# A change to a kernel

A Trainium2 kernel in Tile for eight cores. Each change is traced through the code before it is run; then its result is given, and at the end why.

## The inputs

From the reference program:

~~~python
D_MODEL = 1024
BATCH = 1
SEQ = 256
DEPTH = 1
GRID_W = 64
CTX_LEN = 256
N_HEADS = 8
N_KV_HEADS = 2
Q_PER_KV = N_HEADS // N_KV_HEADS
HEAD_DIM = 64
ATTN_WIDTH = N_HEADS * HEAD_DIM
KV_WIDTH = N_KV_HEADS * HEAD_DIM
WINDOW = 128
ATTN_BLOCK = 128
SGU_HEADS = 8
SGU_HEAD_DIM = 64
SGU_WIDTH = SGU_HEADS * SGU_HEAD_DIM
SGU_CHUNK = 128
MIX_WIDTH = ATTN_WIDTH + SGU_WIDTH
KV_START = ATTN_WIDTH
KV_END = ATTN_WIDTH + 2 * KV_WIDTH
IN_WIDTH = KV_END + 2 * SGU_WIDTH
N_EXPERTS = 32
TOP_K = 4
D_FF_EXPERT = 1024
SWIGLU_LIMIT = 7.0
SWIGLU_ALPHA = 1.702
MOE_BLOCK = 256
ROPE_THETA = 10000.0
EPS = 1e-6
N_MOD = 6
kernel_name = "hybrid_swa_sgu_moe_dit_block"
_drawn_inputs = setup_float32
def setup_float32(seed: int = 0) -> dict:
    key = jax.random.key(0)
    ks = jax.random.split(key, 27)
    f32 = jnp.float32
    def nrm(k, shape, scale):
        return jax.random.normal(k, shape, f32) * scale
    def gain(k, shape):
        return 1.0 + 0.02 * jax.random.normal(k, shape, f32)
    L = DEPTH
    return {
        "x": nrm(ks[0], (BATCH, SEQ, D_MODEL), 1.0),
        "c": nrm(ks[1], (BATCH, D_MODEL), 1.0),
        "ctx": nrm(ks[2], (BATCH, CTX_LEN, D_MODEL), 1.0),
        "c_ctx": nrm(ks[3], (D_MODEL,), 1.0),
        "w_ada": nrm(ks[4], (L, D_MODEL, N_MOD * D_MODEL), 0.5 * D_MODEL ** -0.5),
        "b_ada": nrm(ks[5], (L, N_MOD * D_MODEL), 0.02),
        "g_pre_mix": gain(ks[6], (L, D_MODEL)),
        "g_post_mix": gain(ks[7], (L, D_MODEL)),
        "g_pre_ffn": gain(ks[8], (L, D_MODEL)),
        "g_post_ffn": gain(ks[9], (L, D_MODEL)),
        "w_in": nrm(ks[10], (L, D_MODEL, IN_WIDTH), D_MODEL ** -0.5),
        "b_in": nrm(ks[11], (L, IN_WIDTH), 0.02),
        "attn_sink": nrm(ks[12], (L, N_HEADS), 0.5),
        "sgu_ln_g": gain(ks[13], (L, SGU_WIDTH)),
        "sgu_ln_b": nrm(ks[14], (L, SGU_WIDTH), 0.02),
        "sgu_w": nrm(ks[15], (L, SGU_HEADS, SGU_CHUNK, SGU_CHUNK), SGU_CHUNK ** -0.5),
        "sgu_b": gain(ks[16], (L, SGU_HEADS, SGU_CHUNK)),
        "g_attn_out": gain(ks[17], (L, ATTN_WIDTH)),
        "g_sgu_out": gain(ks[18], (L, SGU_WIDTH)),
        "w_out": nrm(ks[19], (L, MIX_WIDTH, D_MODEL), MIX_WIDTH ** -0.5),
        "b_out": nrm(ks[20], (L, D_MODEL), 0.02),
        "w_router": nrm(ks[21], (L, D_MODEL, N_EXPERTS), D_MODEL ** -0.5),
        "b_router": nrm(ks[22], (L, N_EXPERTS), 0.01),
        "w_gate_up": nrm(ks[23], (L, N_EXPERTS, D_MODEL, 2 * D_FF_EXPERT), D_MODEL ** -0.5),
        "b_gate_up": nrm(ks[24], (L, N_EXPERTS, 2 * D_FF_EXPERT), 0.02),
        "w_down": nrm(ks[25], (L, N_EXPERTS, D_FF_EXPERT, D_MODEL), D_FF_EXPERT ** -0.5),
        "b_down": nrm(ks[26], (L, N_EXPERTS, D_MODEL), 0.02),
    }
def setup_float32(seed=0):
    import zlib
    import numpy as np
    out = dict(_drawn_inputs(seed))
    spreads = {}
    factors = {'g_pre_mix': 3.45,
     'g_post_mix': 3.133,
     'g_post_ffn': 8.0,
     'attn_sink': 8.0,
     'sgu_ln_g': 5.034,
     'sgu_ln_b': 4.182,
     'sgu_b': 8.0,
     'g_attn_out': 6.46,
     'g_sgu_out': 4.519,
     'b_out': 4.286,
     'b_router': 3.298,
     'b_gate_up': 8.0,
     'b_down': 8.0}
    for name, (base, spread) in spreads.items():
        noise = np.random.default_rng([zlib.crc32(name.encode()), seed]).standard_normal(out[name].shape)
        drawn = base * np.exp(spread * noise) if base else spread * noise
        out[name] = jnp.asarray(drawn.astype(out[name].dtype))
    for name, factor in factors.items():
        out[name] = (out[name] * factor).astype(out[name].dtype)
    return out
def setup_inputs():
    return {k: jnp.asarray(v).astype(jnp.bfloat16) for k, v in setup_float32(0).items()}
~~~

## The kernel

This version passes the check below. Parts that the changes do not touch are left out, as marked.

~~~python
import numpy as np
import ml_dtypes
from contextlib import ExitStack
import concourse.bass as bass
import concourse.tile as tile
from concourse import mybir
BF = mybir.dt.bfloat16
F32 = mybir.dt.float32
F32R = mybir.dt.float32r
ACT = mybir.ActivationFunctionType
ALU = mybir.AluOpType
AX = mybir.AxisListType
ET = mybir.EngineType
PSUM = bass.MemoryType.PSUM
GROUPS = [list(range(8))]
ALL8 = ("core_a", "core_b", "hbm")
EPS = 1e-6
C = 128
NW = 14
NPRE = 32
def input_shard_spec():
    return {
        "sgu_w": (None, ALL8, None, None),
        "sgu_b": (None, ALL8, None),
        "sgu_ln_g": (None, ALL8),
        "sgu_ln_b": (None, ALL8),
        "attn_sink": (None, ALL8),
        "w_gate_up": (None, ALL8, None, None),
        "b_gate_up": (None, ALL8, None),
        "w_down": (None, ALL8, None, None),
        "b_down": (None, ALL8, None),
    }
def f32_consts():
    n = np.arange(256)
    inv = (10000.0 ** (-np.arange(16, dtype=np.float32) / 16)).astype(np.float32)
    ar = (n // 64).astype(np.float32)[:, None] * inv
    ac = (n % 64).astype(np.float32)[:, None] * inv
    cos = np.concatenate([np.cos(ar), np.cos(ar), np.cos(ac), np.cos(ac)], 1)
    sin = np.concatenate([-np.sin(ar), np.sin(ar), -np.sin(ac), np.sin(ac)], 1)
    tab = np.stack([cos, sin], 0).astype(np.float32)
    return tab.reshape(2, 2, 128, 64).transpose(2, 0, 1, 3).reshape(128, 256).copy()
def row_consts():
    r = np.zeros((32, 8 * 128 + 256 + 5), np.float32)
    for a in range(4):
        for half in range(2):
            for j in range(4):
                c = 128 * (2 * a + half) + 32 * j
                r[8 * a + 2 * j + half, c:c + 32] = 1
    r[0:4, 1024:1152] = [[1], [0], [1], [0]]
    r[0:4, 1152:1280] = [[0], [1], [0], [1]]
    r[16:24, 1280] = 1
    r[:, 1281:1285] = np.arange(32)[:, None] % 4 == np.arange(4)[None, :]
    return r.astype(ml_dtypes.bfloat16)
def bf_consts():
    p = np.arange(128)
    m0 = np.where(p[None, :] > p[:, None], -1e30, 0.0)
    m1 = np.where(p[None, :] < p[:, None], -1e30, 0.0)
    lstrict = (p[:, None] < p[None, :]).astype(np.float32)
    iota = np.broadcast_to(p[None, :], (128, 128))
    sel32 = (p[:, None] % 32 == p[None, :] % 32).astype(np.float32)
    bsel = np.zeros((128, 128))
    for j in range(4):
        bsel[j, 32 * j:32 * j + 32] = 1
    return np.concatenate([m0, m1, lstrict, iota, sel32, bsel], 1).astype(ml_dtypes.bfloat16)
def kernel(tc, ins, outs):
    nc = tc.nc
    out = outs[0]
    V, S, G, T = nc.vector, nc.scalar, nc.gpsimd, nc.tensor
    pid = nc.partition_id()
# ... lines 70 to 72 left out
    with ExitStack() as es:
        cp = es.enter_context(tc.tile_pool(name="cp", bufs=1))
        wp = es.enter_context(tc.tile_pool(name="wp", bufs=1))
        es.enter_context(tc.manual_schedule(engines={ET.PE, ET.DVE, ET.Activation, ET.SP}))
        def wunit(name, dt=BF):
            return wp.tile([128, 4096 if dt is BF else 2048], dt, tag="w", bufs=NW, name=name)
        def W(shape, dt, name):
            return cp.tile(shape, dt, name=name)
# ... lines 81 to 89 left out
        def wload(dst, src, depth=4, after=None):
            i = nc.sync.dma_start(dst, src)
            deps = [winst[-depth]] if len(winst) >= depth else []
            for d in deps + ([after] if after is not None else []):
                tc.add_manual_dep(i.ins, d.ins.name,
                                  mybir.DependencyInfo(mybir.DependencyClass.Sync, mybir.DependencyReason.DATA),
                                  reason="bound the loads in flight")
            winst.append(i)
        for m in range(2):
            wload(wadaA[:, 4 * m:4 * m + 4, :], wa_src[:, 4 * m:4 * m + 4, bass.ds(pid * 256, 256)], depth=3)
        xin = wunit("xin")[:].rearrange("p (t d) -> p t d", t=4)
        wload(xin[:, 0:2, :], ins["x"][0].rearrange("(t p) d -> p t d", p=128), depth=3)
        badar = W([1, 768], BF, "badar")
        nc.scalar.dma_start(badar[:, 0:256], ins["b_ada"][:, bass.ds(pid * 256, 256)])
        nc.scalar.dma_start(badar[:, 256:768], ins["b_ada"][:, bass.ds(2048 + pid * 512, 512)])
        vrow = W([1, 1953], BF, "vrow")
        nc.scalar.dma_start(vrow[:, 0:1792], ins["b_in"][:])
        rowsB = W([81, 128], BF, "rowsB")
        nc.scalar.dma_start(rowsB[0:8, :], ins["g_pre_mix"][0].rearrange("(q p) -> q p", p=128))
        win = wunit("win")[:, 0:2560].rearrange("p (k n) -> p k n", k=8)
        w_in = ins["w_in"][0].rearrange("(k p) n -> p k n", p=128)
        kvh = pid // 4
        offs = [pid * 64, 512 + kvh * 64, 640 + kvh * 64, 768 + pid * 64, 1280 + pid * 64]
        for i in range(5):
            wload(win[:, :, 64 * i:64 * i + 64], w_in[:, :, bass.ds(offs[i], 64)], depth=3)
        wload(xin[:, 2:4, :], ins["ctx"][0].rearrange("(t p) d -> p t d", p=128), depth=3)
        bcst = W([128, 768], BF, "bcst")
        nc.sync.dma_start(bcst[:], bc_d[:])
# ... lines 118 to 122 left out
        for m in range(4):
            wload(wadaB[:, 2 * m:2 * m + 2, :], wa_src[:, 2 * m:2 * m + 2, bass.ds(2048 + pid * 512, 512)], depth=3)
        mask = [bcst[:, 0:128], bcst[:, 128:256]]
        lstrict, iota, sel32b, bsel = (bcst[:, 128 * i:128 * i + 128] for i in (2, 3, 4, 5))
        identb = W([128, 128], BF, "identb")
        G.memset(identb[:], 1.0)
        G.affine_select(identb[:], identb[:], pattern=[[-1, 128]], compare_op=ALU.is_equal, fill=0.0, base=0, channel_multiplier=1)
        onesb = W([128, 512], BF, "onesb")
# ... lines 131 to 137 left out
        V.memset(grow[:], 1.0)
        def gl_(dst, src):
            nc.gpsimd.dma_start(dst, src)
        gl_(vrow[:, 1792:1856], ins["sgu_ln_g"][:])
        gl_(vrow[:, 1856:1920], ins["sgu_ln_b"][:])
        gl_(vrow[:, 1920:1921], ins["attn_sink"][:])
        gl_(vrow[:, 1921:1953], ins["b_router"][:])
        wsg = W([128, 128], BF, "wsg")
        xmid = W([128, 256], F32, "xmid")
        A2 = W([128, 256], F32, "A2")
        hall = W([128, 2, 1024], BF, "hall")
        gall_ = W([128, 2, 32], BF, "gall_")
        colB = W([128, 81], F32, "colB")
        sel32 = W([128, 128], F32, "sel32")
        identf = W([128, 128], F32, "identf")
        bdn = W([4, 1024], BF, "bdn")
        wrt = W([128, 8, 32], BF, "wrt")
        xown = W([32, 1024], BF, "xown")
        borow = W([4, 256], BF, "borow")
# ... lines 157 to 165 left out
        for q in range(2):
            for half, off in ((0, 0), (64, 512)):
                for z in range(2):
                    r0 = off + 256 * q + 128 * z
# ... lines 170 to 175 left out
        pp = pes.enter_context(tc.tile_pool(name="pp", bufs=1))
        def P_(shape, dt, name):
            return pp.tile(shape, dt, name=name)
# ... lines 179 to 191 left out
        with tc.tile_pool(name="psA", bufs=1, space=PSUM) as ps:
            def small(name, dt=F32, n=512):
                return ps.tile([128, n], dt, tag="s", bufs=1, name=name)
            pdum = ps.tile([128, 512], F32, name="pdum")
            def keep_warm(n):
                for _ in range(n):
                    T.matmul(pdum[:], onesb[:, 0:128], onesb[:], start=True, stop=True)
# ... lines 199 to 213 left out
            pmA = small("pmA")
            with tc.collective(replica_groups=GROUPS, shared_outs=[mA_[:]], sems=1) as cc:
                (recv,) = cc.sems
                T.matmul(pmA[0:4, 0:256], hi4[:], badar[:, 0:256], start=True, stop=False)
                for k in range(8):
                    T.matmul(pmA[0:4, 0:256], cl[:, k, :], wadaA[:, k, :], start=False, stop=k == 7)
                V.tensor_copy(msA[:], pmA[0:4, 0:256])
                cc.remote_dma_broadcast_einops(mA_[:], msA[:], remote_sem=recv, repeat="R m (a f) -> S (R a) m f", sizes={"a": 2})
                cc.wait_inc(recv, 16, acquire=[mA_[:]])
            gl_(wsg[:], ins["sgu_w"][0, 0])
            gl_(rowsB[8:16, 0:64], ins["g_attn_out"][0].rearrange("(h c) -> h c", c=64))
            gl_(rowsB[8:16, 64:128], ins["g_sgu_out"][0].rearrange("(h c) -> h c", c=64))
            gl_(rowsB[80:81, :], ins["sgu_b"][0])
            gl_(rowsB[16:80, :], ins["b_gate_up"][0].rearrange("e (c p) -> (e c) p", p=128))
            pB = small("pB", BF, 1024)
            T.transpose(pB[:, 0:8], rowsB[0:8, :], identb[0:8, 0:8])
            gpre = P_([128, 8], F32, "gpre")
            V.tensor_copy(gpre[:], pB[:, 0:8])
            sq = P_([128, 1024], BF, "sq")
            ss = P_([128, 4], F32, "ss")
# ... lines 234 to 236 left out
            def xtrans(m):
                pt = ps.tile([128, 2048], BF, tag="x", bufs=2, name=f"pt{m}")
                for t in range(2):
                    for k in range(8):
                        o = 1024 * t + 128 * k
                        T.transpose(pt[:, o:o + 128], xin[:, 2 * m + t, 128 * k:128 * k + 128], identb[:])
                return pt[:].rearrange("p (t k n) -> p t k n", t=2, k=8)
            def xsq(t):
                S.activation(sq[:], xin[:, t, :], ACT.Square, accum_out=ss[:, t:t + 1])
            def rs_(t0):
                V.tensor_scalar(rst[:, t0:t0 + 2], ss[:, t0:t0 + 2], 1.0 / 1024, EPS, op0=ALU.mult, op1=ALU.add)
                G.tensor_tensor(rstd[:, t0:t0 + 2], rst[:, t0:t0 + 2], mh[:, 0:2], op=ALU.pow)
# ... lines 249 to 272 left out
            pq = [ps.tile([128, 512], F32, name=f"pq{t}") for t in range(2)]
            c4 = P_([4, 320], F32, "c4")
            def hl_x(k):
                if k % 2:
                    S.mul(hh[0][:, 0, k, :], xTb[:, k, :], aS[:, 1, k:k + 1])
                else:
                    V.tensor_scalar_mul(hh[0][:, 0, k, :], xTb[:, k, :], aS[:, 1, k:k + 1])
                V.scalar_tensor_tensor(hh[0][:, 1, k, :], xTb[:, k, :], aS[:, 1, k:k + 1], hh[0][:, 0, k, :], op0=ALU.mult, op1=ALU.subtract)
            def hl_c(k):
                if k in (0, 4):
                    V.tensor_scalar_mul(hh[1][:, 0, k, :], xTc[:, k, :], aS[:, 0, k:k + 1])
                else:
                    S.mul(hh[1][:, 0, k, :], xTc[:, k, :], aS[:, 0, k:k + 1])
                V.scalar_tensor_tensor(hh[1][:, 1, k, :], xTc[:, k, :], aS[:, 0, k:k + 1], hh[1][:, 0, k, :], op0=ALU.mult, op1=ALU.subtract)
            def proj(m, k):
                for t in range(2):
                    o = pq[t][:, 0:320] if m == 0 else pq[t][:, 320:448]
                    w = win[:, k, :] if m == 0 else win[:, k, 64:192]
                    for v in range(2):
                        T.matmul(o, hh[m][:, v, k, 128 * t:128 * t + 128], w, start=k == 0 and v == 0, stop=k == 7 and v == 1)
            for k in range(8):
# ... lines 294 to 311 left out
                if k == 6:
                    pcb = small("pcb")
                    T.matmul(pcb[:, 0:320], cselc, c4[:], start=True, stop=False)
                    T.matmul(pcb[:, 0:320], onesb[0:1, 0:128], brow[:], start=False, stop=True)
                    T.matmul(pcb[:, 320:448], cselx, c4[:, 64:192], start=True, stop=False)
                    T.matmul(pcb[:, 320:448], onesb[0:1, 0:128], brow[:, 64:192], start=False, stop=True)
            rs_(2)
            G.tensor_copy(rc[:, 0:1024], rcb[:, 0:1024])
            pmB = ps.tile([128, 1024], F32, tag="x", bufs=2, name="pmB")
            T.matmul(pmB[0:4, 0:512], hi4[:], badar[:, 256:768], start=True, stop=False)
            for k in range(8):
                hl_c(k)
                proj(1, k)
                T.matmul(pmB[0:4, 0:512], cl[:, k, :], wadaB[:, k, :], start=False, stop=k == 7)
                if k == 1:
                    S.copy(cbx[:], pcb[:, 0:448])
            pw = small("pw", BF, 1024)
            T.transpose(pw[:, 0:128], wsg[:], identb[:])
            T.transpose(pw[:, 128:209], rowsB[:], identb[0:81, 0:81])
            for t in range(2):
                V.scalar_tensor_tensor(pj[:, t, 0:128], pq[t][:, 0:128], rstd[:, t:t + 1], cbx[:, 0:128], op0=ALU.mult, op1=ALU.add)
                S.mul(uvp[:, t, :], pq[t][:, 128:320], rstd[:, t:t + 1])
            for t in range(2):
                V.scalar_tensor_tensor(pjc[:, t, :], pq[t][:, 320:448], rstd[:, 2 + t:3 + t], cbc[:], op0=ALU.mult, op1=ALU.add)
            S.copy(msB[:], pmB[0:4, 0:512])
            S.copy(wsT[:], pw[:, 0:128])
            S.copy(colB[:], pw[:, 128:209])
        pieces = []
        wgu, wdn = [], []
        for e in range(4):
            us = []
            for c0 in (0, 1024, 512, 1536):
                t = wunit(f"gu{e}_{c0}")
                v = t[:].rearrange("p (k n) -> p k n", k=8)
                src = ins["w_gate_up"][0, e, :, c0:c0 + 512].rearrange("(k p) n -> p k n", p=128)
                for k in range(0, 8, 2):
                    pieces.append((v[:, k:k + 2, :], src[:, k:k + 2, :]))
                us.append(v)
            wgu.append(us)
            ds_ = []
            for q in range(2):
# ... lines 353 to 359 left out
        for p_ in pieces[:NPRE]:
            wload(*p_)
        with tc.tile_pool(name="ps", bufs=1, space=PSUM) as ps:
            def bank(name, dt=F32, n=512):
                return ps.tile([128, n], dt, tag="b", bufs=7, name=name)
            pdum = ps.tile([128, 512], F32, name="pdumb")
            COS, SIN = rope[:, 0], rope[:, 1]
# ... lines 367 to 371 left out
            for t in range(2):
                E_ = V if t == 0 else G
# ... lines 374 to 420 left out
            with tc.collective(replica_groups=GROUPS, shared_outs=[sall[:]], sems=1) as cc:
# ... lines 422 to 434 left out
                PT = [P_([128, 512], F32, f"PT{n}") for n in range(2)]
# ... lines 436 to 458 left out
            with tc.collective(replica_groups=GROUPS, shared_outs=[orecv[:]], sems=1) as cc:
# ... lines 460 to 474 left out
                po = [bank("po0"), bank("po1")]
                def pv(n):
                    for j in range(4):
                        vv = pj[:, j, 128:192] if j < 2 else pjc[:, j - 2, 64:128]
                        T.matmul(po[n][:, 0:64], PT[n][:, 128 * j:128 * j + 128], vv, start=j == 0, stop=j == 3)
                pv(0)
                mod = P_([32, 128], F32, "mod")
                V.tensor_add(mod[:], mB_[:, 1, :], mB_[:, 3, :])
                V.scalar_tensor_tensor(mod[:], mod[:], onesr, grow[:], op0=ALU.add, op1=ALU.mult)
                V.tensor_copy(sel32[:], sel32b)
                vn = P_([128, 2, 64], F32, "vn")
                for t in range(2):
                    V.tensor_scalar(vn[:, t, :], gv[:, t, :], mv[:, t:t + 1], rv[:, t:t + 1], op0=ALU.subtract, op1=ALU.mult)
                V.tensor_tensor(vn[:], vn[:], vb[:, 0:64].unsqueeze(1).to_broadcast([128, 2, 64]), op=ALU.mult)
                V.tensor_tensor(vn[:], vn[:], vb[:, 64:128].unsqueeze(1).to_broadcast([128, 2, 64]), op=ALU.add)
                pv(1)
                for n in range(2):
                    S.mul(osend[:, n, 0:64], po[n][:, 0:64], rd[:, n:n + 1])
                pmx = bank("pmx")
                T.matmul(pmx[:, 0:128], wsT[:], vn[:].rearrange("p t c -> p (t c)"), start=True, stop=True)
                V.scalar_tensor_tensor(osend[:, :, 64:128], pmx[:, 0:128].rearrange("p (t c) -> p t c", t=2), colB[:, 80:81], gu,
                                       op0=ALU.add, op1=ALU.mult)
                cc.remote_dma_broadcast_einops(orecv[:], osend[:], remote_sem=recv, rearrange="R (S i) t f -> S (t i) R f")
                pmod = [bank("pmod0"), bank("pmod1")]
                def modrow(a):
                    for hf in range(2):
                        o = 256 * (a % 2) + 128 * hf
                        T.matmul(pmod[a // 2][:, o:o + 128], modsel[:, 2 * a + hf, :], mod[:], start=True, stop=True)
                pbo = bank("pbo")
                T.matmul(pbo[:, 0:256], bsel[0:4, :], borow[:], start=True, stop=True)
                for j in range(4):
                    T.matmul(pbo[32 * j:32 * j + 32, 256:512], identb[0:32, 0:32], xown[:, 256 * j:256 * j + 256], start=True, stop=True, tile_position=(0, 32 * j))
                modrow(0)
                modrow(1)
# ... lines 509 to 512 left out
                BO = P_([128, 512], F32, "BO")
# ... lines 514 to 531 left out
            pso = bank("pso")
            def mixmm(hl, w):
                for h in range(8):
                    for q in range(2):
                        for j in range(4):
                            T.matmul(pmix[q][32 * j:32 * j + 32, 0:256], w[64 * q:64 * q + 64, h, :],
                                     wov[h // 4][64 * q:64 * q + 64, h % 4, 256 * j:256 * j + 256],
                                     start=(h == 0 and hl == 0), stop=(h == 7 and hl == 1), tile_position=(64 * q, 32 * j))
# ... lines 540 to 569 left out
            sqj = P_([128, 256], F32, "sqj")
            def sumsq(src, name):
                s1 = P_([128, 1], F32, name + "s")
                V.scalar_tensor_tensor(sqj[:], src[:], 1.0, src[:], op0=ALU.mult, op1=ALU.mult, accum_out=s1[:])
                pr = bank(name + "p")
                return s1, pr
            def rnorm(s1, pr, name):
                T.matmul(pr[:, 0:1], sel32[:], s1[:], start=True, stop=True)
                s2 = P_([128, 1], F32, name + "m")
                V.tensor_scalar(s2[:], pr[:, 0:1], 1.0 / 1024, EPS, op0=ALU.mult, op1=ALU.add)
                r = P_([128, 1], F32, name + "r")
                G.tensor_tensor(r[:], s2[:], mh[:, 0:1], op=ALU.pow)
                return r
# ... lines 583 to 614 left out
            gs = P_([32, 1], F32, "gs")
            with tc.collective(replica_groups=GROUPS, shared_outs=[hall[:], gall_[:]], sems=1) as cc:
                (recv,) = cc.sems
                h2i = V.scalar_tensor_tensor(h2b[:], xS[:], r2[:], SH2[:], op0=ALU.mult, op1=ALU.add)
                for j in range(4):
                    cc.remote_dma_broadcast_einops(hall[:, :, 256 * j:256 * j + 256], h2b[32 * j:32 * j + 32, :], remote_sem=recv,
                                                   repeat="R (t i) f -> S (R i) t f", sizes={"t": 2})
                keep_warm(12)
                V.scalar_tensor_tensor(lg[:], plg[0:32, 0:32], r2[0:32, :], cbl[:], op0=ALU.mult, op1=ALU.add)
                V.max(v8[:], lg[:])
                V.tensor_scalar_mul(nv[:], v8[:, 0:1], -1.0)
                S.activation(ex[:], lg[:], ACT.Exp, bias=nv[:])
                V.scalar_tensor_tensor(gm[:], lg[:], v8[:, 3:4], ex[:], op0=ALU.is_ge, op1=ALU.mult, accum_out=gs[:])
                V.reciprocal(gs[:], gs[:])
                gsi = V.tensor_scalar_mul(gsend[:], gm[:], gs[:])
                cc.remote_dma_broadcast_einops(gall_[:], gsend[:], remote_sem=recv, repeat="R (t i) f -> S (R i) t f", sizes={"t": 2})
                cc.wait_inc(recv, 80, acquire=[hall[:], gall_[:]])
        for i, p_ in enumerate(pieces[NPRE:]):
            wload(*p_, after=h2i if i == 0 else gsi if i == 2 else None)
        pes.close()
        with tc.tile_pool(name="mp", bufs=1) as mp, \
                tc.tile_pool(name="py", bufs=1, space=PSUM) as py, \
                tc.tile_pool(name="pw", bufs=1, space=PSUM) as pw_:
            def bank(name, dt=F32, n=512):
                return pw_.tile([128, n], dt, tag="b", bufs=4, name=name)
            def M_(shape, dt, name, bufs=1):
                return mp.tile(shape, dt, name=name, bufs=bufs)
            y = [[py.tile([128, 512], F32, name=f"y{t}{h}") for h in range(2)] for t in range(2)]
            gall = gall_
            go = M_([128, 2, 4], F32, "go")
            mk = M_([128, 2, 4], BF, "mk")
            mkf = M_([128, 2, 4], F32, "mkf")
            gob = M_([128, 2, 4], BF, "gob")
            V.tensor_copy(go[:], gall[:, :, bass.ds(pid * 4, 4)])
            V.tensor_single_scalar(mk[:], go[:], 0.0, op=ALU.is_gt)
            V.tensor_single_scalar(mkf[:], go[:], 0.0, op=ALU.is_gt)
            pp0 = bank("pos")
            T.matmul(pp0[:, 0:4], lstrict, mk[:, 0, :], start=True, stop=True)
            T.matmul(pp0[:, 4:8], onesb[:, 0:128], mk[:, 0, :], start=True, stop=False)
            T.matmul(pp0[:, 4:8], lstrict, mk[:, 1, :], start=False, stop=True)
            V.tensor_copy(gob[:], go[:])
            pos = M_([128, 2, 4], F32, "pos")
            V.tensor_copy(pos[:], pp0[:, 0:8].rearrange("p (t e) -> p t e", t=2))
            oh = M_([128, 2, 4, C], BF, "oh")
            og = M_([128, 2, 4, C], BF, "og")
            for e in range(4):
                for t in range(2):
                    V.tensor_scalar(oh[:, t, e, :], iota, pos[:, t, e:e + 1], mkf[:, t, e:e + 1], op0=ALU.is_equal, op1=ALU.mult)
                    G.tensor_scalar(og[:, t, e, :], iota, pos[:, t, e:e + 1], go[:, t, e:e + 1], op0=ALU.is_equal, op1=ALU.mult)
            def gather(e):
                xg = M_([128, 8, C], BF, "xg", 2)
                for q in range(2):
                    pxg = bank(f"pxg{e}{q}")
                    for k in range(4):
                        for t in range(2):
                            T.matmul(pxg[:, 128 * k:128 * k + 128], hall[:, t, 128 * (4 * q + k):128 * (4 * q + k) + 128], oh[:, t, e, :],
                                     start=t == 0, stop=t == 1)
                    (V.tensor_copy if q == 0 else S.copy)(xg[:, 4 * q:4 * q + 4, :], pxg[:].rearrange("p (k n) -> p k n", k=4))
                return xg
            sT = M_([128, 4, 256], BF, "sT")
            gT = M_([4, 256], BF, "gT")
            xg = gather(0)
            for e in range(4):
                act = M_([128, 8, C], BF, "act", 2)
                for q in range(4):
                    pgu = bank(f"pgu{e}{q}")
                    half, sub = q // 2, q % 2
                    for gu_ in range(2):
                        for f in range(2):
                            col = 256 * sub + 128 * f
                            o = 256 * gu_ + 128 * f
                            for k in range(8):
                                T.matmul(pgu[:, o:o + 128], wgu[e][2 * half + gu_][:, k, col:col + 128], xg[:, k, :], start=k == 0, stop=k == 7)
                    gc = M_([128, 2, C], F32, "gc", 2)
                    uc = M_([128, 2, C], F32, "uc", 2)
                    for f in range(2):
                        bc = 16 + 16 * e + 2 * q + f
                        V.tensor_scalar(gc[:, f, :], pgu[:, 128 * f:128 * f + 128], colB[:, bc:bc + 1], 7.0, op0=ALU.add, op1=ALU.min)
                        V.tensor_scalar(uc[:, f, :], pgu[:, 256 + 128 * f:256 + 128 * f + 128], colB[:, bc + 8:bc + 9], 7.0, op0=ALU.add, op1=ALU.min)
                    th = M_([128, 2, C], F32, "th", 2)
                    S.activation(th[:], gc[:], ACT.Tanh, scale=0.851)
                    V.tensor_scalar(uc[:], uc[:], -7.0, 1.0, op0=ALU.max, op1=ALU.add)
                    V.scalar_tensor_tensor(gc[:], gc[:], 0.5, uc[:], op0=ALU.mult, op1=ALU.mult)
                    V.scalar_tensor_tensor(act[:, 2 * q:2 * q + 2, :], th[:], 1.0, gc[:], op0=ALU.add, op1=ALU.mult)
                    if e == 0 and q == 1:
                        pgt = bank("pgt", BF, 1024)
                        for t in range(2):
                            T.transpose(pgt[0:4, 128 * t:128 * t + 128], gob[:, t, :], identb[:])
                        S.copy(gT[:], pgt[0:4, 0:256])
                        for ee in range(4):
                            pt = bank(f"psT{ee}", BF, 1024)
                            for t in range(2):
                                T.transpose(pt[:, 128 * t:128 * t + 128], og[:, t, ee, :], identb[:])
                            S.copy(sT[:, ee, :], pt[:, 0:256])
                    if e == 0 and q == 2:
                        for t in range(2):
                            for h in range(2):
                                T.matmul(y[t][h][:], gT[:, 128 * t:128 * t + 128], bdn[:, 512 * h:512 * h + 512], start=True, stop=False)
                if e < 3:
                    xg = gather(e + 1)
                ys = M_([128, 1024], BF, "ys", 2)
                for h in range(2):
                    pd = bank(f"pd{e}{h}")
                    for f in range(8):
                        T.matmul(pd[:], act[:, f, :], wdn[e][f // 4][:, f % 4, 512 * h:512 * h + 512], start=f == 0, stop=f == 7)
                    (V.tensor_copy if h == 0 else S.copy)(ys[:, 512 * h:512 * h + 512], pd[:])
                for h in range(2):
                    for t in range(2):
                        T.matmul(y[t][h][:], sT[:, e, 128 * t:128 * t + 128], ys[:, 512 * h:512 * h + 512], start=False, stop=e == 3)
            yb = M_([128, 2, 1024], BF, "yb")
            for h in range(2):
                for t in range(2):
                    (V.tensor_copy if t == 0 else S.copy)(yb[:, t, 512 * h:512 * h + 512], y[t][h][:])
            yr = M_([32, 8, 1024], BF, "yr")
            with tc.collective(replica_groups=GROUPS, shared_outs=[yr[:]], sems=1) as cc:
                (recv,) = cc.sems
                cc.remote_dma_broadcast_einops(yr[:], yb[:], remote_sem=recv, rearrange="R (S i) t f -> S (t i) R f")
                cc.wait_inc(recv, 16, acquire=[yr[:]])
            pf = bank("pf")
            for r in range(8):
                for j in range(4):
                    T.matmul(pf[32 * j:32 * j + 32, 0:256], identb[0:32, 0:32], yr[:, r, 256 * j:256 * j + 256], start=r == 0, stop=r == 7, tile_position=(0, 32 * j))
            s1 = M_([128, 1], F32, "s1")
            sqf = M_([128, 256], F32, "sqf")
            S.activation(sqf[:], pf[:, 0:256], ACT.Square, accum_out=s1[:])
            fA = M_([128, 256], F32, "fA")
            pr = bank("prf")
            T.matmul(pr[:, 0:1], sel32[:], s1[:], start=True, stop=True)
            V.tensor_mul(fA[:], pf[:, 0:256], A2[:])
# ... lines 744 to 762 left out
~~~

## The check

Each version is built for the chip and then run in the instruction-level simulator with its race detector on. The run must end, and the outputs must be finite and agree with the reference within bounds. A version can fail by a data race, a semaphore race, a deadlock, NaN or inf, wrong values, a read of memory that it has not written, or a refusal by the build. The simulator fills memory that was never written with NaN and refuses most reads of bytes that still belong to an earlier tile. Tile gives a tile its slot at its first write; tiles of one tag take their slots in the order in which the code first writes them, while other ready work may be reordered; a deadlock over slots is found when the kernel is built.

## Change 1, to the kernel above

~~~diff
--- before.py
+++ after.py
@@ -104,7 +104,8 @@
         nc.scalar.dma_start(badar[:, 256:768], ins["b_ada"][:, bass.ds(2048 + pid * 512, 512)])
         vrow = W([1, 1953], BF, "vrow")
         nc.scalar.dma_start(vrow[:, 0:1792], ins["b_in"][:])
-        rowsB = W([81, 128], BF, "rowsB")
+        rowsB = W([17, 128], BF, "rowsB")
+        bgr = W([64, 128], BF, "bgr")
         nc.scalar.dma_start(rowsB[0:8, :], ins["g_pre_mix"][0].rearrange("(q p) -> q p", p=128))
         win = wunit("win")[:, 0:2560].rearrange("p (k n) -> p k n", k=8)
         w_in = ins["w_in"][0].rearrange("(k p) n -> p k n", p=128)
@@ -147,7 +148,7 @@
         A2 = W([128, 256], F32, "A2")
         hall = W([128, 2, 1024], BF, "hall")
         gall_ = W([128, 2, 32], BF, "gall_")
-        colB = W([128, 81], F32, "colB")
+        colB = W([128, 17], F32, "colB")
         sel32 = W([128, 128], F32, "sel32")
         identf = W([128, 128], F32, "identf")
         bdn = W([4, 1024], BF, "bdn")
@@ -223,8 +224,8 @@
             gl_(wsg[:], ins["sgu_w"][0, 0])
             gl_(rowsB[8:16, 0:64], ins["g_attn_out"][0].rearrange("(h c) -> h c", c=64))
             gl_(rowsB[8:16, 64:128], ins["g_sgu_out"][0].rearrange("(h c) -> h c", c=64))
-            gl_(rowsB[80:81, :], ins["sgu_b"][0])
-            gl_(rowsB[16:80, :], ins["b_gate_up"][0].rearrange("e (c p) -> (e c) p", p=128))
+            gl_(rowsB[16:17, :], ins["sgu_b"][0])
+            gl_(bgr[:], ins["b_gate_up"][0].rearrange("e (c p) -> (e c) p", p=128))
             pB = small("pB", BF, 1024)
             T.transpose(pB[:, 0:8], rowsB[0:8, :], identb[0:8, 0:8])
             gpre = P_([128, 8], F32, "gpre")
@@ -327,7 +328,7 @@
                     S.copy(cbx[:], pcb[:, 0:448])
             pw = small("pw", BF, 1024)
             T.transpose(pw[:, 0:128], wsg[:], identb[:])
-            T.transpose(pw[:, 128:209], rowsB[:], identb[0:81, 0:81])
+            T.transpose(pw[:, 128:145], rowsB[:], identb[0:17, 0:17])
             for t in range(2):
                 V.scalar_tensor_tensor(pj[:, t, 0:128], pq[t][:, 0:128], rstd[:, t:t + 1], cbx[:, 0:128], op0=ALU.mult, op1=ALU.add)
                 S.mul(uvp[:, t, :], pq[t][:, 128:320], rstd[:, t:t + 1])
@@ -335,7 +336,7 @@
                 V.scalar_tensor_tensor(pjc[:, t, :], pq[t][:, 320:448], rstd[:, 2 + t:3 + t], cbc[:], op0=ALU.mult, op1=ALU.add)
             S.copy(msB[:], pmB[0:4, 0:512])
             S.copy(wsT[:], pw[:, 0:128])
-            S.copy(colB[:], pw[:, 128:209])
+            S.copy(colB[:], pw[:, 128:145])
         pieces = []
         wgu, wdn = [], []
         for e in range(4):
@@ -492,7 +493,7 @@
                     S.mul(osend[:, n, 0:64], po[n][:, 0:64], rd[:, n:n + 1])
                 pmx = bank("pmx")
                 T.matmul(pmx[:, 0:128], wsT[:], vn[:].rearrange("p t c -> p (t c)"), start=True, stop=True)
-                V.scalar_tensor_tensor(osend[:, :, 64:128], pmx[:, 0:128].rearrange("p (t c) -> p t c", t=2), colB[:, 80:81], gu,
+                V.scalar_tensor_tensor(osend[:, :, 64:128], pmx[:, 0:128].rearrange("p (t c) -> p t c", t=2), colB[:, 16:17], gu,
                                        op0=ALU.add, op1=ALU.mult)
                 cc.remote_dma_broadcast_einops(orecv[:], osend[:], remote_sem=recv, rearrange="R (S i) t f -> S (t i) R f")
                 pmod = [bank("pmod0"), bank("pmod1")]
@@ -629,8 +630,10 @@
                 gsi = V.tensor_scalar_mul(gsend[:], gm[:], gs[:])
                 cc.remote_dma_broadcast_einops(gall_[:], gsend[:], remote_sem=recv, repeat="R (t i) f -> S (R i) t f", sizes={"t": 2})
                 cc.wait_inc(recv, 80, acquire=[hall[:], gall_[:]])
-        for i, p_ in enumerate(pieces[NPRE:]):
-            wload(*p_, after=h2i if i == 0 else gsi if i == 2 else None)
+        def wrest(a, b):
+            for i in range(a, b):
+                wload(*pieces[i], after=h2i if i == NPRE else gsi if i == NPRE + 2 else None)
+        wrest(NPRE, 4 * NW)
         pes.close()
         with tc.tile_pool(name="mp", bufs=1) as mp, \
                 tc.tile_pool(name="py", bufs=1, space=PSUM) as py, \
@@ -640,87 +643,159 @@
             def M_(shape, dt, name, bufs=1):
                 return mp.tile(shape, dt, name=name, bufs=bufs)
             y = [[py.tile([128, 512], F32, name=f"y{t}{h}") for h in range(2)] for t in range(2)]
-            gall = gall_
             go = M_([128, 2, 4], F32, "go")
+            goh = M_([128, 2, 4], F32, "goh")
             mk = M_([128, 2, 4], BF, "mk")
-            mkf = M_([128, 2, 4], F32, "mkf")
             gob = M_([128, 2, 4], BF, "gob")
-            V.tensor_copy(go[:], gall[:, :, bass.ds(pid * 4, 4)])
+            off_ = M_([128, 2, 4], F32, "off_")
+            V.tensor_copy(go[:], gall_[:, :, bass.ds(pid * 4, 4)])
             V.tensor_single_scalar(mk[:], go[:], 0.0, op=ALU.is_gt)
-            V.tensor_single_scalar(mkf[:], go[:], 0.0, op=ALU.is_gt)
             pp0 = bank("pos")
             T.matmul(pp0[:, 0:4], lstrict, mk[:, 0, :], start=True, stop=True)
             T.matmul(pp0[:, 4:8], onesb[:, 0:128], mk[:, 0, :], start=True, stop=False)
             T.matmul(pp0[:, 4:8], lstrict, mk[:, 1, :], start=False, stop=True)
+            T.matmul(pp0[:, 8:12], onesb[:, 0:128], mk[:, 0, :], start=True, stop=False)
+            T.matmul(pp0[:, 8:12], onesb[:, 0:128], mk[:, 1, :], start=False, stop=True)
+            V.tensor_scalar(off_[:], mk[:], -1024.0, 1024.0, op0=ALU.mult, op1=ALU.add)
+            pos = M_([128, 2, 4], F32, "pos")
+            V.tensor_add(pos[:], pp0[:, 0:8].rearrange("p (t e) -> p t e", t=2), off_[:])
+            V.tensor_scalar_mul(goh[:], go[:], 0.5)
             V.tensor_copy(gob[:], go[:])
-            pos = M_([128, 2, 4], F32, "pos")
-            V.tensor_copy(pos[:], pp0[:, 0:8].rearrange("p (t e) -> p t e", t=2))
-            oh = M_([128, 2, 4, C], BF, "oh")
-            og = M_([128, 2, 4, C], BF, "og")
-            for e in range(4):
+            cnt = M_([1, 4], mybir.dt.int32, "cnt")
+            oh = M_([128, 2, 4, 128], BF, "oh")
+            og = M_([128, 2, 4, 2, 64], BF, "og")
+            iob = iota.rearrange("p (u s) -> p u s", u=2)
+            for t in range(2):
+                V.tensor_tensor(oh[:, t, 0:3, 0:64], iota[:, 0:64].unsqueeze(1).to_broadcast([128, 3, 64]),
+                                pos[:, t, 0:3].unsqueeze(2).to_broadcast([128, 3, 64]), op=ALU.is_equal)
+            V.tensor_copy(cnt[:], pp0[0:1, 8:12])
+            for t in range(2):
+                V.tensor_scalar(oh[:, t, 3, :], iota, pos[:, t, 3:4], None, op0=ALU.is_equal)
+                for u in range(2):
+                    G.tensor_tensor(og[:, t, 0:3, u, :], oh[:, t, 0:3, 0:64], goh[:, t, 0:3].unsqueeze(2).to_broadcast([128, 3, 64]), op=ALU.mult)
+                G.tensor_scalar(og[:, t, 3, :, :], iob, pos[:, t, 3:4], goh[:, t, 3:4], op0=ALU.is_equal, op1=ALU.mult)
+            cv = [nc.values_load(cnt[0:1, e:e + 1], min_val=0, max_val=256) for e in range(4)]
+            gT = M_([4, 256], BF, "gT")
+            def gather(ohe, n, tag="xg", bufs=2):
+                xg = M_([128, 8, 128], BF, tag, bufs)
+                for q in range(n // 64):
+                    nk = 512 // n
+                    pxg = bank("pxg")
+                    for k in range(nk):
+                        for t in range(2):
+                            kk = nk * q + k
+                            T.matmul(pxg[:, n * k:n * k + n], hall[:, t, 128 * kk:128 * kk + 128], ohe(t), start=t == 0, stop=t == 1)
+                    (V.tensor_copy if q == 0 else S.copy)(xg[:, nk * q:nk * q + nk, 0:n], pxg[:].rearrange("p (k n) -> p k n", k=nk))
+                return xg
+            def gateup(e, xg, act, n, part):
+                nf = 256 // n
+                pgu = bank("pgu")
+                for f in range(nf):
+                    F = nf * part + f
+                    for u in range(2):
+                        o = 256 * u + n * f
+                        row = 16 * e + 8 * u + F
+                        T.matmul(pgu[:, o:o + n], bgr[:], identb[0:64, row:row + 1].to_broadcast([64, n]), start=True, stop=False)
+                        w = wgu[e][2 * (F // 4) + u]
+                        c = 128 * (F % 4)
+                        for k in range(8):
+                            T.matmul(pgu[:, o:o + n], w[:, k, c:c + 128], xg[:, k, 0:n], start=False, stop=k == 7)
+                gc = M_([128, 256], F32, "gc", 2)
+                uc = M_([128, 256], F32, "uc", 2)
+                th = M_([128, 256], F32, "th", 2)
+                V.tensor_single_scalar(gc[:], pgu[:, 0:256], 7.0, op=ALU.min)
+                V.tensor_scalar(uc[:], pgu[:, 256:512], 7.0, -7.0, op0=ALU.min, op1=ALU.max)
+                S.activation(th[:], gc[:], ACT.Tanh, scale=0.851)
+                V.scalar_tensor_tensor(gc[:], uc[:], 1.0, gc[:], op0=ALU.add, op1=ALU.mult)
+                V.scalar_tensor_tensor(act[:, nf * part:nf * part + nf, 0:n], th[:].rearrange("p (f n) -> p f n", f=nf), 1.0,
+                                       gc[:].rearrange("p (f n) -> p f n", f=nf), op0=ALU.add, op1=ALU.mult)
+            def down(e, act, n, pd, fs):
+                for f in fs:
+                    r0 = 64 * (f % 2) if n == 64 else 0
+                    for h in range(2):
+                        T.matmul(pd[h][r0:r0 + n, :], act[:, f, 0:n], wdn[e][f // 4][:, f % 4, 512 * h:512 * h + 512],
+                                 start=f < 128 // n, stop=f >= 8 - 128 // n, tile_position=(0, r0) if n == 64 else None)
+            def evac(pd, tag="ys", bufs=2):
+                ys = M_([128, 1024], BF, tag, bufs)
+                V.tensor_copy(ys[:, 0:512], pd[0][:])
+                S.copy(ys[:, 512:1024], pd[1][:])
+                return ys
+            def slots_T(oge, tag="sT", bufs=2):
+                st_ = M_([128, 256], BF, tag, bufs)
+                pt = bank("psT", BF, 1024)
                 for t in range(2):
-                    V.tensor_scalar(oh[:, t, e, :], iota, pos[:, t, e:e + 1], mkf[:, t, e:e + 1], op0=ALU.is_equal, op1=ALU.mult)
-                    G.tensor_scalar(og[:, t, e, :], iota, pos[:, t, e:e + 1], go[:, t, e:e + 1], op0=ALU.is_equal, op1=ALU.mult)
-            def gather(e):
-                xg = M_([128, 8, C], BF, "xg", 2)
-                for q in range(2):
-                    pxg = bank(f"pxg{e}{q}")
-                    for k in range(4):
-                        for t in range(2):
-                            T.matmul(pxg[:, 128 * k:128 * k + 128], hall[:, t, 128 * (4 * q + k):128 * (4 * q + k) + 128], oh[:, t, e, :],
-                                     start=t == 0, stop=t == 1)
-                    (V.tensor_copy if q == 0 else S.copy)(xg[:, 4 * q:4 * q + 4, :], pxg[:].rearrange("p (k n) -> p k n", k=4))
-                return xg
-            sT = M_([128, 4, 256], BF, "sT")
-            gT = M_([4, 256], BF, "gT")
-            xg = gather(0)
-            for e in range(4):
-                act = M_([128, 8, C], BF, "act", 2)
-                for q in range(4):
-                    pgu = bank(f"pgu{e}{q}")
-                    half, sub = q // 2, q % 2
-                    for gu_ in range(2):
-                        for f in range(2):
-                            col = 256 * sub + 128 * f
-                            o = 256 * gu_ + 128 * f
-                            for k in range(8):
-                                T.matmul(pgu[:, o:o + 128], wgu[e][2 * half + gu_][:, k, col:col + 128], xg[:, k, :], start=k == 0, stop=k == 7)
-                    gc = M_([128, 2, C], F32, "gc", 2)
-                    uc = M_([128, 2, C], F32, "uc", 2)
-                    for f in range(2):
-                        bc = 16 + 16 * e + 2 * q + f
-                        V.tensor_scalar(gc[:, f, :], pgu[:, 128 * f:128 * f + 128], colB[:, bc:bc + 1], 7.0, op0=ALU.add, op1=ALU.min)
-                        V.tensor_scalar(uc[:, f, :], pgu[:, 256 + 128 * f:256 + 128 * f + 128], colB[:, bc + 8:bc + 9], 7.0, op0=ALU.add, op1=ALU.min)
-                    th = M_([128, 2, C], F32, "th", 2)
-                    S.activation(th[:], gc[:], ACT.Tanh, scale=0.851)
-                    V.tensor_scalar(uc[:], uc[:], -7.0, 1.0, op0=ALU.max, op1=ALU.add)
-                    V.scalar_tensor_tensor(gc[:], gc[:], 0.5, uc[:], op0=ALU.mult, op1=ALU.mult)
-                    V.scalar_tensor_tensor(act[:, 2 * q:2 * q + 2, :], th[:], 1.0, gc[:], op0=ALU.add, op1=ALU.mult)
-                    if e == 0 and q == 1:
-                        pgt = bank("pgt", BF, 1024)
-                        for t in range(2):
-                            T.transpose(pgt[0:4, 128 * t:128 * t + 128], gob[:, t, :], identb[:])
-                        S.copy(gT[:], pgt[0:4, 0:256])
-                        for ee in range(4):
-                            pt = bank(f"psT{ee}", BF, 1024)
-                            for t in range(2):
-                                T.transpose(pt[:, 128 * t:128 * t + 128], og[:, t, ee, :], identb[:])
-                            S.copy(sT[:, ee, :], pt[:, 0:256])
-                    if e == 0 and q == 2:
-                        for t in range(2):
-                            for h in range(2):
-                                T.matmul(y[t][h][:], gT[:, 128 * t:128 * t + 128], bdn[:, 512 * h:512 * h + 512], start=True, stop=False)
-                if e < 3:
-                    xg = gather(e + 1)
-                ys = M_([128, 1024], BF, "ys", 2)
-                for h in range(2):
-                    pd = bank(f"pd{e}{h}")
-                    for f in range(8):
-                        T.matmul(pd[:], act[:, f, :], wdn[e][f // 4][:, f % 4, 512 * h:512 * h + 512], start=f == 0, stop=f == 7)
-                    (V.tensor_copy if h == 0 else S.copy)(ys[:, 512 * h:512 * h + 512], pd[:])
+                    T.transpose(pt[:, 128 * t:128 * t + 128], oge(t), identb[:])
+                S.copy(st_[:], pt[:, 0:256])
+                return st_
+            def combine(st_, ys, last=False):
                 for h in range(2):
                     for t in range(2):
-                        T.matmul(y[t][h][:], sT[:, e, 128 * t:128 * t + 128], ys[:, 512 * h:512 * h + 512], start=False, stop=e == 3)
+                        T.matmul(y[t][h][:], st_[:, 128 * t:128 * t + 128], ys[:, 512 * h:512 * h + 512], start=False, stop=last)
+            def pds():
+                return [bank("pd0"), bank("pd1")]
+            def extra(e, off, n):
+                oh2 = M_([128, 2, 128], BF, f"oh2{n}")
+                og2 = M_([128, 2, 2, 64], BF, f"og2{n}")
+                for t in range(2):
+                    V.tensor_scalar(oh2[:, t, 0:n], iota[:, 0:n], float(off), pos[:, t, e:e + 1], op0=ALU.add, op1=ALU.is_equal)
+                    if n == 128:
+                        V.tensor_scalar_mul(og2[:, t].rearrange("p u s -> p (u s)"), oh2[:, t, :], goh[:, t, e:e + 1])
+                    else:
+                        for u in range(2):
+                            V.tensor_scalar_mul(og2[:, t, u, :], oh2[:, t, 0:64], goh[:, t, e:e + 1])
+                xg2 = gather(lambda t: oh2[:, t, 0:n], n, f"xg{n}", 1)
+                act2 = M_([128, 8, 128], BF, f"act{n}")
+                for part in range(n // 32):
+                    gateup(e, xg2, act2, n, part)
+                st2 = slots_T(lambda t: og2[:, t].rearrange("p u s -> p (u s)"), f"sT{n}", 1)
+                pd2 = pds()
+                down(e, act2, n, pd2, range(8))
+                combine(st2, evac(pd2, f"ys{n}", 1))
+            def beyond(e, first):
+                with tc.If(cv[e] > first, preferred_fallthrough_block=False):
+                    if first == 64:
+                        extra(e, 64, 64)
+                        with tc.If(cv[e] > 128, preferred_fallthrough_block=False):
+                            extra(e, 128, 128)
+                    else:
+                        extra(e, 128, 128)
+            def ohb(e):
+                return lambda t: oh[:, t, e, 0:64 if e < 3 else 128]
+            def ogb(e):
+                return lambda t: og[:, t, e].rearrange("p u s -> p (u s)")
+            xg = gather(ohb(0), 64)
+            act = M_([128, 8, 128], BF, "act", 2)
+            gateup(0, xg, act, 64, 0)
+            for e in range(3):
+                gateup(e, xg, act, 64, 1)
+                if e == 0:
+                    pgt = bank("pgt", BF, 1024)
+                    for t in range(2):
+                        T.transpose(pgt[0:4, 128 * t:128 * t + 128], gob[:, t, :], identb[:])
+                    S.copy(gT[:], pgt[0:4, 0:256])
+                st_ = slots_T(ogb(e))
+                n2 = 64 if e < 2 else 128
+                xg = gather(ohb(e + 1), n2)
+                if e == 0:
+                    for t in range(2):
+                        for h in range(2):
+                            T.matmul(y[t][h][:], gT[:, 128 * t:128 * t + 128], bdn[:, 512 * h:512 * h + 512], start=True, stop=False)
+                pd = pds()
+                down(e, act, 64, pd, range(8))
+                ys = evac(pd)
+                combine(st_, ys)
+                beyond(e, 64)
+                wrest(4 * NW + 24 * e, min(96, 4 * NW + 24 * e + 24))
+                act = M_([128, 8, 128], BF, "act", 2)
+                if e < 2:
+                    gateup(e + 1, xg, act, 64, 0)
+            for part in range(4):
+                gateup(3, xg, act, 128, part)
+            st_ = slots_T(ogb(3))
+            beyond(3, 128)
+            pd = pds()
+            down(3, act, 128, pd, range(8))
+            combine(st_, evac(pd), last=True)
             yb = M_([128, 2, 1024], BF, "yb")
             for h in range(2):
                 for t in range(2):
~~~

### Trace

1. The diff, hunk by hunk.
- `rowsB` shrinks to 17 rows; new `bgr` [64,128] in `cp`; `colB` becomes [128,17].
- `sgu_b` moves to row 16, and `b_gate_up` goes to `bgr`.
- The transpose of `rowsB` becomes 17 columns, `pw[:, 128:145]`; `S.copy(colB...)` follows, and the SGU bias becomes `colB[:, 16:17]`.
- Weight loads split into `wrest(NPRE, 56)` and later calls in the expert loop.
- Routing: `off_`, `goh`, `cnt`, new `oh`/`og` layouts, `cv` registers.
- Expert loop: experts 0 to 2 run 64 slots, expert 3 runs 128; conditional `extra` blocks; the bias enters by matmul; `down` packs two halves of a bank. PSUM tag "b" keeps 4 slots, `y` 4 banks.

2. Does every row of the small tables have a writer? `rowsB[0:8]` is written by the first load, `[8:16]` by two column halves, `[16:17]` by `sgu_b`. That is all 17. The transpose reads `rowsB[:]` with `identb[0:17, 0:17]`. The Trainium skill's PSUM page warns that an odd-count 2-byte transpose zeroes the half-word after its last element. That is column 145 of `pw`, which nobody reads; `wsT` takes 0:128 and `colB` takes 128:145. The printed former uses of rows 16 to 80 (`bc`, `colB[:, 80:81]`) are gone or renumbered; other uses of `colB` are in left-out lines.

3. Bias matmul: `T.matmul(pgu[:, o:o + n], bgr[:], identb[0:64, row:row + 1].to_broadcast([64, n]), start=True...)`. K=64, M=128, and the output is `bgr[row, m]` on every column. First: e=0, F=0, u=0 gives row 0. Middle: e=1, F=5, u=1 gives 16+8+5=29. Last: e=3, F=7, u=1 gives 63. With 16 chunks per expert, gates are 0..7 and ups 8..15, which agrees. Both operands are bf16 and start at partition 0.

4. Do the groups in the `pgu` bank disturb one another? For n=64, nf=4 and o = 256u + 64f; each group runs start, eight adds and stop before the next starts. A later start clears bits of the whole bank, but the finished groups are never added to again, and data stays. For n=128, nf=2 with four parts. The weight index `2 * (F // 4) + u` matches the unit order 0, 1024, 512, 1536: F=4,u=0 gives unit 2 (column 512), which is right.

5. Activation algebra. Formerly gc·0.5·(uc+1)·(th+1). Now the 0.5 sits in `goh`, and `og` carries `goh`. `uc` is clipped to ±7 and then gets +1. The down bias uses `gob` from unscaled `go`. The values agree.

6. Slot positions. `off_` is 1024 for an unrouted token and 0 for a routed one; `pos` is rank + off_. An unrouted token has at least 1024, so neither iota 0..127 nor iota+128 (up to 255) matches. `oh` for experts 0..2 writes columns 0:64 only, and `ohb` reads 0:64 for e<3. Expert 3 writes all 128. `og` gets both u halves for 0..2, and `iob` covers 128 for expert 3, so `ogb` reads written bytes.

7. Gather. n=64: one q, nk=8, bank width 8·64=512. n=128: two q, nk=4. `xg[:, ..., 0:n]` is written, and `gateup` reads `xg[:, k, 0:n]`. `act` is likewise written and read at 0:n. No unwritten column is touched.

8. Does `down` at n=64 break the written bits? f=0 starts rows 0:64, f=1 starts rows 64:128; `start=f < 2`, `stop=f >= 6`. The Trainium skill's PSUM page gives the cleared region as bank × written quadrants, so f=1 clears quadrants 2 and 3 only and leaves f=0's sum. Even f sum in the low half, odd f in the high half. `combine` contracts 128 rows of `st_`, whose halves are both the 64-slot gate, so the halves add. These are column tiles (0,0) and (0,64), not row tiles, so the row-tile collision does not arise. For n=128, start at f=0 and stop at f=7. `tile_position=None` is taken as the unset value; no printed line shows the default.

9. Overflow. `extra(e, 64, 64)` covers ranks 64..127 and its nested block 128..255; expert 3 has `extra(3, 128, 128)`. `n // 32` gives 2 and 4 parts, matching nf=4 and nf=2. Inside, `oh2` and `og2` are written at 0:n and both u halves. `cnt` comes from `pp0[0:1, 8:12]`, the sum over both token halves, at most 256 and exact in int32. The vector copy precedes `values_load`.

10. Weight slots. Per expert there are 16 gate-up pieces, and the split's constants imply 8 down pieces: 24 pieces, 6 units, 96 in all (the down lines are left out). `wrest(32, 56)` ends at unit 13. After expert 0: 56..79, units 14..19, into slots of units 0..5, all expert 0. Their last readers, `beyond(0, 64)` included, precede the loads. After expert 1: 80..95, units 20..23, over units 6..9, expert 1. After expert 2: `range(104, 96)` is empty. Expert 2 needs units 12..17, present before `gateup(2, ...)`; expert 3 needs 18..23, present before its first part. No load waits on a later reader, so no cycle. `after` keeps h2i at 32 and gsi at 34.

11. PSUM slots. Can tag "b" lock? At each `beyond`, `pgu`, `pxg`, `psT` and the evacuated `pd` have had their last reads; before expert 3 `pd` is taken after `beyond`. `down` holds two banks, so four suffice. `y` starts with `gT` at e=0 before the first `combine`; later adds use start False, and `last=True` comes after `beyond(3, 128)`.

12. Conditional blocks and engines. Every core may branch differently, but no remote transfer lies inside one; the collective follows all of them. `gc`, `uc` and `th` are reused inside with two slots, written before being read. `extra` uses V, S and T only. Pool never touches PSUM: `og` reads `oh`, `goh`, `pos` and `iota`, all SBUF. Tile supplies waits across an If; how the builder handles loads in flight there is not shown.

13. Space. The additions in `mp` are six 2048-byte tiles plus six 512-byte tiles, about 15 KiB, less 1 KiB from `sT`. `w` is 112 KiB and the printed `mp` tiles come to about 62 KiB, leaving over 30 KiB of about 208 for `cp`, whose printed part is about 22 KiB. The exact total cannot be formed.

14. Weighing. No printed line gives a certain fault. The riskiest new access is the refill of expert weight slots beside conditional readers; emitting `wrest(4 * NW + 24 * e, ...)` after `beyond(e, 64)` closes it. The remaining doubts are the builder's handling of registers and conditionals. The forecast is a pass.

Verdict before the run: it passes the check (chance of passing: 77 in 100).

### Result

The version passed the check.

## Why change 1 passed

A near version deadlocked:

~~~text
concourse.bass_interp.DeadlockException: Deadlock detected!
Tile xg_1364 (needed by I-1355, BassTileConditionalBlock from kernel.py::755) is waiting for a slot of tag 'xg' (without tag= or offset=, a tile's tag is its name) of pool 'mp' (bufs=2); only 1 of that tag's slots is held (by xg_1307), but this control-flow block can't start until as many are free as its body uses.
If the tiles on a line above must be live at the same time, raise bufs= for their tag or give some of them another tag.
Core 0, ins I-1815, InstDMACopy from kernel.py::91 deadlocked waiting for instruction I-1355, BassTileConditionalBlock from kernel.py::755 to start in instruction I-1815
[cut]
~~~

From that version to this one (the hunks that bear on the fault; 3 others are left out):

~~~diff
--- before.py
+++ after.py
@@ -677,6 +677,6 @@
             cv = [nc.values_load(cnt[0:1, e:e + 1], min_val=0, max_val=256) for e in range(4)]
             gT = M_([4, 256], BF, "gT")
-            def gather(ohe, n):
-                xg = M_([128, 8, 128], BF, "xg", 2)
+            def gather(ohe, n, tag="xg", bufs=2):
+                xg = M_([128, 8, 128], BF, tag, bufs)
                 for q in range(n // 64):
                     nk = 512 // n
~~~

The place most easily broken is `beyond(e, 64)`. It is written after `xg = gather(ohb(e + 1), n2)`, while the readers of that `xg` in `gateup` come after the block. One of the two slots of tag `xg` is therefore held across the block.

In the near version `extra` also gathered into tag `xg` with two slots. With `first == 64` the If body holds `extra(e, 64, 64)` and, nested, `extra(e, 128, 128)`, so it uses two. The message states the rule: the block "can't start until as many are free as its body uses". Only one slot was held, by `xg_1307`, likely the next expert's gather. It is freed by matmuls that PE, under `manual_schedule`, likely runs after the block. The block waits for that release, which stands behind it. The blocked `InstDMACopy` is likely a refill by `wrest`, waiting on the block.

Here `extra` calls `gather(lambda t: oh2[:, t, 0:n], n, f"xg{n}", 1)`, so the body needs one slot each of `xg64` and `xg128`, which nothing outside holds. `act{n}`, `sT{n}` and `ys{n}` are split likewise; the message does not name those tags. The tags still shared, `b`, `gc`, `uc` and `th`, have had their last reads written before each block. The simulator pass settles nothing about the chip.

The trace in hindsight. The forecast was right. The trace reached the outcome without meeting the real risk. Step 11 tested slots only for PSUM tag "b" and step 12 only `gc`, `uc` and `th`; neither counted `xg`, held across `beyond(e, 64)`. Step 14 ranked the weight refill as riskiest, while the near version failed over `xg`, with a load only waiting behind it. Recounted: 24 pieces and 6 units per expert, row 29, 15 KiB of extra tiles and the empty `range(104, 96)` all hold. Step 10 rested on left-out down lines, step 8 on a guess about `tile_position=None`, and step 13 on a partial total. The pass settles, for the build, the doubts about registers, conditionals and space.

To carry over. When a Tile conditional block allocates from tags also used outside it, count the slots its whole body uses, nested blocks included, against those held by tiles whose readers come after the block.
